# A change to a kernel

A Trainium2 kernel in raw Bass. Each change is traced through the code before it is run; then its result is given, and at the end why.

## The inputs

From the reference program:

~~~python
D_MODEL = 1024
BATCH = 1
SEQ = 256
DEPTH = 2
GRID_W = 64
CTX_LEN = 256
HEAD_DIM = 64
N_Q_HEADS = 8
N_KV_HEADS = 2
Q_PER_KV = N_Q_HEADS // N_KV_HEADS
D_ATTN = N_Q_HEADS * HEAD_DIM
D_KV = N_KV_HEADS * HEAD_DIM
WINDOW = 128
BLOCK = 128
ROPE_THETA = 10000.0
D_SSM = D_MODEL // 2
SSM_GROUP = 16
N_SSM_GROUPS = D_SSM // SSM_GROUP
SSM_STATE = 64
D_IN = D_ATTN + 2 * D_KV + D_SSM + 2 * D_MODEL
D_FF = 2816
N_EXPERTS = 8
TOP_K = 2
D_FF_EXPERT = 3584
N_DENSE = (DEPTH + 1) // 2
N_MOE = DEPTH // 2
RMS_EPS = 1e-6
NEG_INF = -1e30
kernel_name = 'hybrid_dit_window_gqa_s5_moe'
_drawn_inputs = setup_inputs
def setup_inputs(seed: int = 0) -> dict:
    key = jax.random.key(seed)
    ks = iter(jax.random.split(key, 40))
    f32 = jnp.float32
    def nrm(shape, s):
        return s * jax.random.normal(next(ks), shape, f32)
    D = D_MODEL
    G, P, H = N_SSM_GROUPS, SSM_STATE, SSM_GROUP
    n_idx = jnp.arange(P, dtype=f32)
    return {
        'x': nrm((BATCH, SEQ, D), 1.0),
        'c': nrm((BATCH, D), 1.0),
        'ctx': nrm((BATCH, CTX_LEN, D), 1.0),
        'c_ctx': nrm((D,), 1.0),
        'w_mod': nrm((DEPTH, D, 6 * D), 0.5 * D ** -0.5),
        'b_mod': nrm((DEPTH, 6 * D), 0.02),
        'norm_g': 1.0 + nrm((DEPTH, 4, D), 0.02),
        'w_in': nrm((DEPTH, D, D_IN), D ** -0.5),
        'attn_sink': nrm((DEPTH, N_Q_HEADS), 0.5),
        'ssm_a_re': -0.5 + nrm((DEPTH, 2, G, P), 0.01),
        'ssm_a_im': math.pi * n_idx + nrm((DEPTH, 2, G, P), 0.01),
        'ssm_log_dt': jax.random.uniform(next(ks), (DEPTH, 2, G), f32, math.log(1e-3), math.log(1e-1)),
        'ssm_b_re': nrm((DEPTH, 2, G, P, H), (2.0 * H) ** -0.5),
        'ssm_b_im': nrm((DEPTH, 2, G, P, H), (2.0 * H) ** -0.5),
        'ssm_c_re': nrm((DEPTH, 2, G, H, P), (2.0 * P) ** -0.5),
        'ssm_c_im': nrm((DEPTH, 2, G, H, P), (2.0 * P) ** -0.5),
        'ssm_d': nrm((DEPTH, D_SSM), 1.0),
        'w_glu': nrm((DEPTH, D_SSM, D_SSM), D_SSM ** -0.5),
        'b_glu': nrm((DEPTH, D_SSM), 0.02),
        'w_branch_attn': nrm((DEPTH, D_ATTN, D), D_ATTN ** -0.5),
        'w_branch_ssm': nrm((DEPTH, D_SSM, D), D_SSM ** -0.5),
        'w_out': nrm((DEPTH, D, D), D ** -0.5),
        'w_ffn_gate': nrm((N_DENSE, D, D_FF), D ** -0.5),
        'w_ffn_up': nrm((N_DENSE, D, D_FF), D ** -0.5),
        'w_ffn_down': nrm((N_DENSE, D_FF, D), D_FF ** -0.5),
        'w_router': nrm((N_MOE, D, N_EXPERTS), D ** -0.5),
        'b_router': nrm((N_MOE, N_EXPERTS), 0.01),
        'w_exp_gate': nrm((N_MOE, N_EXPERTS, D, D_FF_EXPERT), D ** -0.5),
        'w_exp_up': nrm((N_MOE, N_EXPERTS, D, D_FF_EXPERT), D ** -0.5),
        'w_exp_down': nrm((N_MOE, N_EXPERTS, D_FF_EXPERT, D), D_FF_EXPERT ** -0.5),
    }
def setup_inputs(seed=0):
    import zlib
    import numpy as np
    out = dict(_drawn_inputs(seed))
    spreads = {}
    factors = {'attn_sink': 8.0, 'ssm_a_re': 6.668, 'b_glu': 8.0, 'b_router': 4.232}
    for name, (base, spread) in spreads.items():
        noise = np.random.default_rng([zlib.crc32(name.encode()), seed]).standard_normal(out[name].shape)
        drawn = base * np.exp(spread * noise) if base else spread * noise
        out[name] = __import__('jax').numpy.asarray(drawn.astype(out[name].dtype))
    for name, factor in factors.items():
        out[name] = (out[name] * factor).astype(out[name].dtype)
    return out
~~~

## The kernel

This version passes the check below. Parts that the changes do not touch are left out, as marked.

~~~python
from contextlib import ExitStack
import numpy as np
import concourse.bass as bass
from concourse import mybir
F = mybir.dt.float32
R = mybir.dt.float32r
I32 = mybir.dt.int32
ACT = mybir.ActivationFunctionType
ALU = mybir.AluOpType
AX = mybir.AxisListType.X
P = 128
L = 2
D = 1024
KT = D // P
N = 512
TT = N // P
CTX = 256
# ... lines 18 to 22 left out
G = 32
H = 16
T = 8
# ... lines 26 to 29 left out
FC = 256
EPS = 1e-6
# ... lines 32 to 37 stand in the diff
INV_LN2 = 1.4426950408889634
def toks(l):
    return [0, 1, 2, 3] if l == 0 else [2, 3]
class Banks:
# ... lines 42 to 45 left out
    def begin(self, pe, key, bank, i=None, per=0):
        if self.uses[bank] > 0:
            pe.wait_ge(self.free[bank], self.uses[bank] if i is None else self.uses[bank] + i * per)
        self.uses[bank] += 1
        assert key not in self.emptied, key
        self.emptied[key] = (self.free[bank], self.uses[bank], per, bank)
    def end(self, ins, key, per=0):
        bank = self.emptied[key][3]
        self.fulls[bank] += 1
        ins.then_inc(self.full[bank], 1)
        self.filled[key] = (self.full[bank], self.fulls[bank], per)
    def end_unit(self, ins, key, unit, per=0):
        ins.then_inc(self.w_used, 1)
        self.filled[key] = (self.w_used, unit + 1, per)
    def wait(self, eng, key, i=None, turns_back=0):
        sem, count, per = self.filled[key]
        count -= turns_back * per
        eng.wait_ge(sem, count if i is None else count + i * per)
    def release(self, ins, key):
        ins.then_inc(self.emptied[key][0], 1)
    def released(self, eng, key, i=None, turns_back=0):
        sem, count, per, _ = self.emptied[key]
        count -= turns_back * per
        eng.wait_ge(sem, count if i is None else count + i * per)
# ... lines 70 to 81 left out
        for nb in range(12):
# ... lines 83 to 94 left out
        for nb in range(2):
            rows(("pa", l, nb), a["w_branch_attn"][l], 0, 4, nb * 512, 512)
            rows(("pb", l, nb), a["w_branch_ssm"][l], 0, 4, nb * 512, 512)
        for nb in range(2):
# ... lines 99 to 116 left out
EC = 512
# ... lines 118 to 129 left out
def build_program(nc, a, consts, out):
    units = weight_units(a)
    U = {u[0]: n for n, u in enumerate(units)}
# ... lines 133 to 137 left out
    with ctx:
# ... lines 139 to 143 left out
        def sb(name, shape, dt, at):
            return nc.alloc_sbuf_tensor_at(name, shape, dt, offset=at)
        r_raw, r_split = region(3 * 8192), region(3 * 16384)
        r_x, r_ht, r_ot = region(16384), region(32768), region(16384)
        r_gb, r_qk, r_qs = region(8192), region(12288), region(10240)
        r_uy, r_small, r_ring = region(8192), region(15104), region(10240)
# ... lines 150 to 152 left out
        X = sb("X", [P, TT, D], F, r_x)
        S = sb("ssm_state", [P, 2, G, C], F, r_x)
# ... lines 155 to 201 left out
        HTF = sb("HT_f32", [P, KT, CTX], F, r_uy)
        SIL = sb("silu", [P, 2, 512], F, r_uy)
        HF = sb("hidden_f", [P, 2, 512], F, r_uy + 4096)
        PW = sb("powers", [P, 2, T + 1, G], F, r_small)
        BB = sb("b_bar", [P, 2, G, H], F, r_small + 2304)
        CC = sb("c_mat", [P, 2, G, H], F, r_small + 2304 + 4096)
        A8 = sb("a_chunk", [P, 2, 2, G], F, r_small + 2304 + 8192)
        PG = sb("powers_in_out", [P, 2, 2, T, G], F, r_small + 11008)
        BT = sb("b_bar_tmp", [P, 2, 512], F, r_small + 11008)
        GP = sb("in_mats_pre", [P, 2, 4, P], F, r_qs + 4096)
        GT = sb("in_mats_t", [P, 2, 4, P], F, r_qs)
        DR = sb("ssm_skip", [H, G, H], F, r_qs + 8192)
        ZS = sb("zoh", [P, 16, G], F, r_ring + 8192)
        TM = sb("tmp", [P, 512], F, r_ring + 8192)
        CW = sb("cond_cols", [P, 2, KT, P], R, r_ring)
        STG = sb("stage", [P, 2, 512], F, r_ring)
        JUNK = sb("junk", [P, 2, D], F, r_ring)
# ... lines 219 to 226 stand in the diff
            size = 4 * int(np.prod(shape[1:]))
            t = sb(name, shape, dt, cur[0])
            cur[0] += (size + 31) // 32 * 32
            return t
        CT = small("consts", [P, 768 + 128])
        EYE = CT[:, 0:128]
# ... lines 233 to 241 left out
        SS = small("sumsq", [P, TT])
# ... lines 243 to 245 left out
        DTR = small("ssm_dt", [P, G])
        ARI = small("ssm_a_rows", [G, 2, P])
        ZI = small("zoh_int", [P, G], I32)
# ... lines 249 to 259 left out
        banks_t = [ctx.enter_context(nc.psum_tensor(f"bank{i}", [P, 512], F)) for i in range(8)]
# ... lines 261 to 271 left out
        banks = Banks(full, free, w_used)
        dve_step, act_step, pool_step = sem("dve_step"), sem("act_step"), sem("pool_step")
# ... lines 274 to 276 left out
        ld_cols, ld_x, ld_gb, cols_ready = sem("ld_cols"), sem("ld_x"), sem("ld_gb"), sem("cols_ready")
        sq_done, ms_ready, rt_done = sem("sq_done"), sem("ms_ready"), sem("rt_done")
        xn_ready, ht_hi, ht_ready = sem("xn_ready"), sem("ht_hi"), sem("ht_ready")
# ... lines 280 to 285 left out
        ld_ssm, ld_skip, ang_ready, sin_done = sem("ld_ssm"), sem("ld_skip"), sem("ang_ready"), sem("sin_done")
        prep_done, gp_ready, v_fwd = sem("prep_done"), sem("in_pre"), sem("v_fwd")
# ... lines 288 to 292 left out
        y_zero, x_new, x_stored = sem("y_zero"), sem("x_new"), sem("x_stored")
# ... lines 294 to 299 left out
        LD_SSM = 14 * 16
        xn_ready_at = {(0, 0): 4, (0, 1): 8, (1, 0): 12, (1, 1): 14}
        ht_ready_at = {(0, 0): 8, (0, 1): 16, (1, 0): 24, (1, 1): 32}
        att_items = lambda l: [(t, h) for t in toks(l) for h in range(NH)]
        att_base = [0, 4 * NH]
        norm_no = {(0, 0): 0, (0, "r0"): 1, (0, 1): 2, (0, "r1"): 3, (1, 0): 4, (1, "r0"): 5, (1, 1): 6, (1, "r1"): 7}
        x_new_at = {(0, 0): 4, (0, 1): 8, (1, 0): 10, (1, 1): 12}
        ld_x_at = {(0, 0): 32, (0, 1): 64, (0, 2): 64, (1, 0): 64, (1, 1): 80, (1, 2): 80}
# ... lines 308 to 314 left out
        def _(pe):
            def unit(key):
                n = U[key]
# ... lines 318 to 320 left out
            def mm3(outp, lhs, rhs, start, stop):
                for j, (x, w) in enumerate(MM3):
                    ins = nc.tensor.matmul(outp, lhs(x, w), rhs(x, w), start=start and j == 0, stop=stop and j == 2)
# ... lines 324 to 329 stand in the diff
            banks.end(nc.tensor.transpose(bank(6)[:, 0:16], CV[:, :], EYE[0:16, 0:16]), "cond")
# ... lines 331 to 336 stand in the diff
                        if hf == 0:
                            banks.begin(pe, key, nb % 4)
# ... lines 339 to 341 left out
                        if hf == 1:
                            banks.end_unit(ins, key, U[("mod", l, nb, hf)])
# ... lines 344 to 349 left out
            def norm(l, n, tiles):
                pe.wait_ge(xn_ready, xn_ready_at[(l, n)])
                for k in range(KT):
                    key = ("norm", l, n, k)
                    b = 6 + k % 2
                    banks.begin(pe, key, b)
                    for t in tiles:
                        ins = nc.tensor.transpose(bank(b)[:, t * P:(t + 1) * P], YA[:, t, k * P:(k + 1) * P], EYE)
                    banks.end(ins, key)
# ... lines 359 to 377 left out
            def inproj(l):
                pe.wait_ge(ht_ready, ht_ready_at[(l, 0)])
# ... lines 380 to 413 left out
            def attention(l):
# ... lines 415 to 445 left out
                def pv(i):
# ... lines 447 to 458 left out
                    if h == NH - 1:
                        banks.end(ins, key)
                n = len(items)
                for i in range(n + 3):
                    if i < n:
                        scores(i)
                    if 2 <= i < n + 2:
# ... lines 466 to 482 stand in the diff
                    b = 6 + q % 2
                    s = q // 2
                    banks.begin(pe, ("uc", l, q), b)
                    for g in range(8):
                        gl = (8 * q + g) % 16
                        ins = nc.tensor.transpose(bank(b)[:, g * C:(g + 1) * C],
                                                  UP[s * C:(s + 1) * C, gl, :, :].rearrange("p t h -> p (t h)"),
                                                  EYE[s * C:(s + 1) * C, s * C:(s + 1) * C])
                    banks.end(ins, ("uc", l, q))
# ... lines 492 to 571 left out
            def merge(l):
# ... lines 573 to 592 left out
                for nb in range(2):
                    for hf in range(2):
                        w = unit(("out", l, nb, hf))
                        for t in toks(l):
                            key = ("out", l, nb, t)
                            if hf == 0:
                                banks.begin(pe, key, t)
# ... lines 600 to 602 left out
                            if hf == 1 and t == 3:
                                banks.end_unit(ins, key, U[("out", l, nb, hf)])
                            elif hf == 1:
                                banks.end(ins, key)
                            elif t == 3:
                                ins.then_inc(w_used, 1)
# ... lines 609 to 614 stand in the diff
                            b = (4 if kind == "g" else 6) + f
                            key = ("f" + kind, c, f)
                            banks.begin(pe, key, b)
# ... lines 618 to 620 left out
                            if f == 0:
                                banks.end(ins, key)
# ... lines 623 to 721 left out
            def router():
# ... lines 723 to 740 left out
                banks.end(ins, "rank")
                for nb in (1, 0):
                    banks.begin(pe, ("ye0", nb), nb, None, MOE_USES[nb])
                    ins = nc.tensor.matmul(bank(nb)[:, :], PUT[:, 0, :], YA[:, 2, nb * 512:(nb + 1) * 512],
                                           start=True, stop=True)
# ... lines 746 to 752 stand in the diff
                ssm_in(l)
# ... lines 754 to 758 left out
                norm(l, 1, toks(l))
                if l == 0:
                    pe.wait_ge(ht_ready, ht_ready_at[(l, 1)])
# ... lines 762 to 770 left out
        def _(act):
            chain = Chain(act, act_step)
            rounded = [0]
            def round_to(n, i=None, past=0):
                last = NU + past if i is None else EUNITS + 3
                while rounded[0] <= min(n, last - 1):
                    u = rounded[0]
                    full_u = u if i is None else NU + u
                    slot = full_u % 3
                    if i is None:
                        act.wait_ge(w_landed[slot], 16 * (u // 3 + 1))
                        if u >= 3:
                            act.wait_ge(w_used, u - 2)
                    else:
                        act.wait_ge(w_landed[slot], 16 * (full_u // 3 + 1) + i * (16 * EUNITS // 3))
                        act.wait_ge(w_used, full_u - 2 + i * EUNITS)
                    nc.scalar.activation(split[:, slot, 0, :], raw[:, slot, :], ACT.Copy).then_inc(w_round, 1)
                    rounded[0] += 1
            banks.wait(act, "cond")
            banks.release(nc.scalar.activation(CF[:, :], banks_t[6][:, 0:16], ACT.Silu), "cond")
            banks.released(act, "cond")
# ... lines 792 to 798 stand in the diff
                k = norm_no[(l, n)]
                nc.scalar.nop().then_inc(sq_done, 1)
                act.wait_ge(ms_ready, k + 1)
                a0, a1 = tiles[0], tiles[-1] + 1
                nc.scalar.activation(RS[:, a0:a1], RS[:, a0:a1], ACT.Sqrt).then_inc(rt_done, 1)
            def norm_hi(l, n, c0):
                for k in range(KT):
                    banks.released(act, ("norm", l, n, k))
                    nc.scalar.activation(HT[:, 0, k, c0:N], TN[:, k % 2, c0:N], ACT.Copy).then_inc(ht_hi, 1)
            def square_sums(l, n, src, tiles):
                for t in tiles:
                    y = src[:, t - 2 if (l, n) == (1, "r1") else t, :]
                    chain(nc.scalar.activation(JUNK[:, t % 2, :], y, ACT.Square, accum_out=SS[:, t:t + 1]))
                nc.scalar.nop().then_inc(sq_done, 1)
                act.wait_ge(ms_ready, norm_no[(l, n)] + 1)
                a0, a1 = tiles[0], tiles[-1] + 1
                nc.scalar.activation(RS[:, a0:a1], RS[:, a0:a1], ACT.Sqrt).then_inc(rt_done, 1)
            def store_x(l, n):
                tiles = toks(l)
                act.wait_ge(x_new, x_new_at[(l, n)])
                if (l, n) == (1, 1):
                    for t in (2, 3):
                        act.dma_start(out[0, (t - 2) * P:(t - 1) * P, :], X[:, t, :]).then_inc(out_stored, 16)
                    act.wait_ge(out_stored, 32)
                elif (l, n) == (0, 1):
# ... lines 824 to 832 stand in the diff
                round_to(U[("kv", l)] + 2)
                for t in range(4):
                    banks.wait(act, ("kv", l, t))
                    nc.scalar.activation(V[:, t, :], banks_t[t][:, P:2 * P], ACT.Copy).then_inc(v_ready, 1)
                round_to(U[("u", l, 1)] + 2)
                for t in range(4):
# ... lines 839 to 841 left out
                    elif l > 0:
# ... lines 843 to 981 left out
                norm(l, 1, toks(l))
                if l == 0:
                    norm_hi(l, 1, c0)
                def ffn():
# ... lines 986 to 991 stand in the diff
                                if c > 0:
                                    banks.released(act, ("fu", c - 1, f))
                                banks.release(nc.scalar.activation(SIL[:, f, :], banks_t[4 + f][:, :], ACT.Silu), ("fg", c, f))
                        elif kind == "u":
# ... lines 996 to 1000 left out
                    act.wait_ge(w_used, U[("d", DFF // FC - 1)] + 1)
# ... lines 1002 to 1059 left out
        def _(dve):
# ... lines 1061 to 1063 left out
            def split_to(n, i=None, past=0):
                last = NU + past if i is None else EUNITS + 3
                while split_n[0] <= min(n, last - 1):
# ... lines 1067 to 1070 left out
                    V_.tensor_tensor(split[:, slot, 1, :], raw[:, slot, :], split[:, slot, 0, :].bitcast(F),
                                     ALU.subtract).then_inc(w_split, 1)
                    split_n[0] += 1
            def lo(out_, src, hi, sem=None):
                ins = V_.tensor_tensor(out_, src, hi.bitcast(F), ALU.subtract)
                return ins.then_inc(sem, 1) if sem is not None else ins
            V_.memset(CW[:, :, :, :].bitcast(F), 0.0).then_inc(cond_zero, 1)
# ... lines 1078 to 1083 stand in the diff
                for nb in range(12):
                    m = 12 * l + nb
                    split_to(U[("mod", l, nb, 1)] + 2)
                    banks.wait(dve, ("mod", l, nb))
# ... lines 1088 to 1090 left out
                    banks.release(V_.tensor_tensor(st, banks_t[nb % 4][0:2, :], BM[:, l, nb * 512:(nb + 1) * 512], ALU.add),
                                  ("mod", l, nb))
                    if nb // 2 in (2, 5):
                        j = nb // 2 // 3
# ... lines 1095 to 1177 stand in the diff
                banks.released(dve, ("cols", l))
                for s in range(2):
# ... lines 1180 to 1183 left out
            def rstd(l, n, tiles):
                k = norm_no[(l, n)]
                a0, a1 = tiles[0], tiles[-1] + 1
                dve.wait_ge(sq_done, k + 1)
                V_.tensor_scalar(RS[:, a0:a1], SS[:, a0:a1], 1.0 / D, EPS, ALU.mult, ALU.add).then_inc(ms_ready, 1)
                dve.wait_ge(rt_done, k + 1)
                chain(V_.reciprocal(RS[:, a0:a1], RS[:, a0:a1]))
            def norm(l, n, tiles):
                rstd(l, n, tiles)
                for t in tiles:
                    V_.tensor_scalar(YA[:, t, :], X[:, t, :], RS[:, t:t + 1], None, ALU.mult).then_inc(xn_ready, 1)
                for k in range(KT):
                    key = ("norm", l, n, k)
                    b = banks_t[6 + k % 2]
                    banks.wait(dve, key)
                    kk = ht_ready_at[(l, n)] - 8 + k
                    if kk >= 2 and (l, n) != (1, 1):
                        dve.wait_ge(ht_ready, kk - 1)
                    dst = (lambda s: HTF[:, k, :]) if (l, n) == (1, 1) else (lambda s: TN[:, k % 2, s * CTX:(s + 1) * CTX])
                    for s in sorted({t // 2 for t in tiles}):
                        c = s * 32 + 16 * n + k
                        ins = V_.tensor_scalar(dst(s), b[:, s * CTX:(s + 1) * CTX], AF[:, s, n, k:k + 1],
                                               COLS[:, c:c + 1], ALU.mult, ALU.add)
                    banks.release(ins, key)
                    if (l, n) != (1, 1) and k > 0:
                        norm_lo(l, n, k - 1, tiles[0] * P)
                if (l, n) != (1, 1):
                    norm_lo(l, n, KT - 1, tiles[0] * P)
            def norm_lo(l, n, k, a0):
                banks.released(dve, ("norm", l, n, k))
                dve.wait_ge(ht_hi, ht_ready_at[(l, n)] - 8 + k + 1)
                lo(HT[:, 1, k, a0:N], TN[:, k % 2, a0:N], HT[:, 0, k, a0:N], ht_ready)
            def rope(src, dst, nh, t, key, done):
# ... lines 1217 to 1220 left out
                t0 = TM[:, 0:nh * 32].rearrange("p (a b c) -> p a b c", b=shape[2], c=32)
                t1 = TM[:, 256:256 + nh * 32].rearrange("p (a b c) -> p a b c", b=shape[2], c=32)
# ... lines 1223 to 1229 left out
                V_.tensor_tensor(dst(1), dst(1), t1, ALU.add).then_inc(done, 1)
# ... lines 1231 to 1328 left out
            def ssm_out(l):
                dve.wait_ge(ld_skip, 16 * (l + 1))
                chain(V_.tensor_tensor(DR[:, :, :], DR[:, :, :], EYE[0:H, 0:H].unsqueeze(1).broadcast_to([H, G, H]), ALU.mult))
                for q in range(9):
                    if q < 8:
# ... lines 1334 to 1344 left out
                        V_.tensor_tensor(o[1], o[1], tm, ALU.subtract).then_inc(h_ready, 1)
# ... lines 1346 to 1397 left out
            def residual(l, n):
                rstd(l, f"r{n}", toks(l))
                dve.wait_ge(ld_gb, 32 * (2 * l + n + 1))
                dve.wait_ge(ld_x, ld_x_at[(l, n + 1)])
                for t in toks(l):
                    y = YA[:, t - 2 if (l, n) == (1, 1) else t, :]
                    chain(V_.scalar_tensor_tensor(y, y, RS[:, t:t + 1], GB[:, t // 2, :], ALU.mult, ALU.mult))
                    V_.tensor_tensor(X[:, t, :], X[:, t, :], y, ALU.add).then_inc(x_new, 1)
                dve.wait_ge(x_new, x_new_at[(l, n)])
            def ffn():
# ... lines 1408 to 1413 stand in the diff
                            banks.wait(dve, ("fu", c, f))
                            if 2 * c + f >= 2:
                                dve.wait_ge(hc_ready, 2 * c + f - 1)
                            banks.release(V_.tensor_tensor(HF[:, f, :], banks_t[6 + f][:, :], SIL[:, f, :], ALU.mult),
# ... lines 1418 to 1421 left out
                    elif kind == "d":
# ... lines 1423 to 1434 left out
            def picks(dst, j, sem, gates=None):
# ... lines 1436 to 1529 left out
            def plan():
# ... lines 1531 to 1545 left out
                for k in range(MAXB - NE):
# ... lines 1547 to 1551 left out
                    for src, dst in rows:
                        chain(V_.tensor_tensor(OV[:, 3, :], OV[:, 2, :], src, ALU.mult))
                        chain(V_.tensor_reduce(dst, OV[:, 3, :], AX, ALU.add))
                    chain(V_.tensor_scalar(SLOT[:, :, b:b + 1], SLOT[:, :, b:b + 1], -float(P), None, ALU.add))
                chain(V_.memset(SLOT[:, :, MAXB:MAXB + 1], -1.0))
                chain(V_.memset(GB_[:, :, MAXB:MAXB + 1], 0.0))
# ... lines 1558 to 1564 stand in the diff
                ssm_in(l)
                split_to(U[("gate", l, 7)] + 2)
# ... lines 1567 to 1570 left out
                split_to(U[("out", l, 1, 1)] + 2)
                residual(l, 0)
                norm(l, 1, toks(l))
# ... lines 1574 to 1596 left out
                dve.nop().then_inc(ya_done, 1)
                residual(l, 1)
        @block.gpsimd
        def _(pool):
            pool.dma_start(CT[:, :], consts[:, 0:896]).then_inc(ld_const, 16)
            pool.dma_start(CV[8:16, :], a["c"].rearrange("b (k p) -> (b k) p", p=P)).then_inc(ld_cond, 16)
            pool.dma_start(CV[0:8, :], a["c_ctx"].rearrange("(k p) -> k p", p=P)).then_inc(ld_cond, 16)
            for s in range(2):
# ... lines 1605 to 1614 stand in the diff
                        pool.dma_start(BI[h, r, :, :], a[name][l, d].rearrange("g p h -> p g h")).then_inc(ld_ssm, 16)
# ... lines 1616 to 1628 stand in the diff
                    gates_seen = 0
                    for m in range(12 * L):
# ... lines 1631 to 1634 left out
                        else:
                            banks.released(pool, ("mod", ll, nb))
                        pool.dma_start(modrow[ll, :, nb * 512:(nb + 1) * 512], MS[:, m % 2, :]).then_inc(mod_stored[m % 2], 16)
                    for x in range(2):
                        pool.wait_ge(mod_stored[x], 16 * 6 * L)
# ... lines 1640 to 1645 left out
                pool.dma_start(SK[:, :], a["attn_sink"][l].partition_broadcast(P)).then_inc(ld_sink, 16)
                for x in range(2):
                    pool.wait_ge(u_stored[x], 32 * (l + 1))
                pool.wait_ge(prep_done, l + 1)
# ... lines 1650 to 1653 left out
                for s in range(2):
                    h = slice(64 * s, 64 * s + 64)
                    nc.gpsimd.tensor_copy(UP[h, :, :, :].rearrange("p g t h -> p t g h"),
                                          UU[h, :, :].rearrange("p t (g h) -> p t g h", g=H)).then_inc(u_grouped, 1)
# ... lines 1658 to 1667 left out
                for c in range(1, C - 1):
# ... lines 1669 to 1671 left out
                    nc.gpsimd.tensor_tensor(m0, A8[:, 0, :, :], state, ALU.mult).then_inc(pool_step, 1)
                    nc.gpsimd.tensor_tensor(m1, A8[:, 1, :, :], state[:, ::-1, :], ALU.mult).then_inc(pool_step, 1)
# ... lines 1674 to 1680 left out
                for half in range(l, 2):
                    low = S[64:P, :, :, 32 * half:32 * half + 16]
                    high = S[64:P, :, :, 32 * half + 16:32 * half + 32]
                    for dst, src in ((REV[64:P], low), (low, high[:, :, :, ::-1]), (high, REV[64:P][:, :, :, ::-1])):
                        nc.gpsimd.tensor_copy(dst, src).then_inc(pool_step, 1)
# ... lines 1686 to 1688 left out
                pool.nop().then_inc(rec_done, 1)
# ... lines 1690 to 1692 left out
                for ft in range(8):
                    if ft >= 2:
                        pool.wait_ge(m_f, 8 * l + ft - 1)
                    elif ft == 0:
# ... lines 1697 to 1699 left out
                for n_ in range(2):
                    if n_ == 0:
# ... lines 1702 to 1707 stand in the diff
                    if (l, n_) == (0, 0):
                        pool.dma_start(X[:, 0:2, :], a["ctx"][0].rearrange("(t p) d -> p t d", p=P)).then_inc(ld_x, 16)
                        pool.dma_start(X[:, 2:4, :], a["x"][0].rearrange("(t p) d -> p t d", p=P)).then_inc(ld_x, 16)
                    elif (l, n_) == (1, 0):
                        pool.dma_start(X[:, 2:4, :], xscr[CTX:N, :].rearrange("(t p) d -> p t d", p=P)).then_inc(ld_x, 16)
                    elif (l, n_) == (1, 1):
                        pool.dma_start(TAB[:, :, :], consts[:, 896:1152].rearrange("p (a b) -> p a b", a=2)).then_inc(ld_tab, 16)
        @block.sync
        def _(sp):
            loaded = [0]
            def load_to(n):
                while loaded[0] <= min(n, NU - 1):
# ... lines 1720 to 1722 left out
                    _, src, nk, ncol = units[u]
                    sp.dma_start(raw[:, u % 3, :].rearrange("p (a n) -> p a n", a=nk), src).then_inc(w_landed[u % 3], 16)
# ... lines 1725 to 1737 left out
            sp.dma_start(BR[:, :], a["b_router"][0].partition_broadcast(P)).then_inc(ld_wr, 16)
# ... lines 1739 to 1741 left out
            def load_unit(n, expert, i):
# ... lines 1743 to 1747 left out
                if kind == "d":
                    src = w[c * EC + h * 256:c * EC + (h + 1) * 256, :]
                else:
                    src = w[h * 512:(h + 1) * 512, c * EC:(c + 1) * EC]
                nk = 2 if kind == "d" else 4
                sp.dma_start(raw[:, slot, :].rearrange("p (a n) -> p a n", a=nk),
                             src.rearrange("(a p) n -> p a n", p=P)).then_inc(w_landed[slot], 16)
# ... lines 1755 to 1771 left out
    before = (np.arange(P)[:, None] < np.arange(P)[None, :]).astype(f)
# ... lines 1773 to 1796 left out
~~~

## The check

Each version is built for the chip and then run in the instruction-level simulator with its race detector on. The run must end, and the outputs must be finite and agree with the reference within bounds. A version can fail by a data race, a semaphore race, a deadlock, NaN or inf, wrong values, a read of memory that it has not written, or a refusal by the build. The simulator fills memory that was never written with NaN and refuses most reads of bytes that still belong to an earlier tile.

## Change 1, to the kernel above

~~~diff
--- before.py
+++ after.py
@@ -32,6 +32,9 @@
 NEG = -(2.0 ** 103)
 MM3 = ((0, 0), (0, 1), (1, 0))
 TWO_PI = 6.283185307179586
+PREP_PARTS = 13
+PREP_SIN = 5
+PREP0, PREP1 = 9, 6
 PI_PARTS = (6.28125, 0.0019353071693331003, 1.0253131677018246e-11)
 ROUND = 12582912.0
 LN2 = (0.693359375, -2.1219444005469057e-4)
@@ -219,8 +222,8 @@
         TN = sb("norm_tmp", [P, 2, 512], F, r_ring + 4096)
         SGT = sb("glu_sig", [P, 2, 512], F, r_ring)
         SF = sb("ssm_out_f", [P, 2, 512], F, r_ring + 4096)
-        CI = sb("c_rows", [P, 2, 4, 2, 64], F, r_uy)
-        BI = sb("b_rows", [P, 2, G, H], F, r_uy + 4096)
+        CI_ = [sb(f"c_rows{l}", [P, 2, 4, 2, 64], F, (r_uy, r_ring)[l]) for l in range(L)]
+        BI_ = [sb(f"b_rows{l}", [P, 2, G, H], F, (r_uy, r_ring)[l] + 4096) for l in range(L)]
         names = iter(range(10 ** 6))
         cur = [r_const]
         def small(name, shape, dt=F):
@@ -324,6 +327,17 @@
                 return ins
             def bank(i):
                 return banks_t[i]
+            def ssm_prep(l):
+                pe.wait_ge(ld_ssm, LD_SSM * (l + 1))
+                for r in range(2):
+                    banks.begin(pe, ("arow", l, r), 6 + r)
+                    banks.end(nc.tensor.transpose(bank(6 + r)[:, 0:G], ARI[:, r, :], EYE[0:G, 0:G]), ("arow", l, r))
+                for r in range(2):
+                    banks.begin(pe, ("crow", l, r), 4 + r)
+                    for b in range(4):
+                        ins = nc.tensor.transpose(bank(4 + r)[:, b * P:(b + 1) * P],
+                                                  CI_[l][:, r, b, :, :].rearrange("p a b -> p (a b)"), EYE)
+                    banks.end(ins, ("crow", l, r))
             pe.wait_ge(ld_const, 16)
             pe.wait_ge(ld_cond, 32)
             banks.begin(pe, "cond", 6)
@@ -331,6 +345,8 @@
             pe.wait_ge(cond_ready, 1)
             for l in range(L):
                 for nb in range(12):
+                    if (l, nb) == (0, PREP0 - 1):
+                        ssm_prep(0)
                     key = ("mod", l, nb)
                     for hf in range(2):
                         w = unit(("mod", l, nb, hf))
@@ -466,17 +482,6 @@
                         turn(i - 2)
                     if i >= 3:
                         pv(i - 3)
-            def ssm_prep(l):
-                pe.wait_ge(ld_ssm, LD_SSM * (l + 1))
-                for r in range(2):
-                    banks.begin(pe, ("arow", l, r), 6 + r)
-                    banks.end(nc.tensor.transpose(bank(6 + r)[:, 0:G], ARI[:, r, :], EYE[0:G, 0:G]), ("arow", l, r))
-                for r in range(2):
-                    banks.begin(pe, ("crow", l, r), 4 + r)
-                    for b in range(4):
-                        ins = nc.tensor.transpose(bank(4 + r)[:, b * P:(b + 1) * P],
-                                                  CI[:, r, b, :, :].rearrange("p a b -> p (a b)"), EYE)
-                    banks.end(ins, ("crow", l, r))
             def ssm_in(l):
                 pe.wait_ge(u_grouped, 2 * (l + 1))
                 for q in range(4):
@@ -609,6 +614,8 @@
             def ffn():
                 base = U[("g", 0)]
                 for n, (kind, c) in enumerate(ffn_order(DFF // FC)):
+                    if n == PREP1:
+                        ssm_prep(1)
                     w = unit((kind, c))
                     if kind in "gu":
                         for f in range(2):
@@ -746,7 +753,6 @@
                 banks.end(ins, ("ye0", 0), MOE_FULLS[0])
                 gather("ga0")
             for l in range(L):
-                ssm_prep(l)
                 columns(l)
                 norm(l, 0, range(4))
                 inproj(l)
@@ -792,7 +798,14 @@
             act.wait_ge(cond_zero, 1)
             nc.scalar.activation(CW[:, 0, :, 0:2], CF[:, :].rearrange("p (s k) -> p k s", s=2), ACT.Copy)\
                 .then_inc(cond_hi, 1)
-            round_to(U[("mod", L - 1, 11, 1)] + 2)
+            def sines(l):
+                act.wait_ge(ang_ready, l + 1)
+                nc.scalar.activation(ZS[:, 7, :], ZS[:, 6, :], ACT.Sin)
+                nc.scalar.activation(ZS[:, 8, :], ZS[:, 6, :], ACT.Sin, scale=0.5).then_inc(sin_done, 1)
+            for m in range(12 * L):
+                round_to(U[("mod", m // 12, m % 12, 1)] + 2)
+                if m == PREP0 + PREP_SIN:
+                    sines(0)
             def norm(l, n, tiles):
                 for t in tiles:
                     chain(nc.scalar.activation(JUNK[:, t % 2, :], X[:, t, :], ACT.Square, accum_out=SS[:, t:t + 1]))
@@ -824,9 +837,6 @@
                     act.dma_start(xscr.rearrange("(t p) d -> p t d", p=P), X[:, :, :]).then_inc(x_stored, 16)
             for l in range(L):
                 c0 = 0 if l == 0 else CTX
-                act.wait_ge(ang_ready, l + 1)
-                nc.scalar.activation(ZS[:, 7, :], ZS[:, 6, :], ACT.Sin)
-                nc.scalar.activation(ZS[:, 8, :], ZS[:, 6, :], ACT.Sin, scale=0.5).then_inc(sin_done, 1)
                 act.wait_ge(ld_x, ld_x_at[(l, 0)])
                 norm(l, 0, list(range(4)))
                 norm_hi(l, 0, 0)
@@ -986,6 +996,8 @@
                     base = U[("g", 0)]
                     for n, (kind, c) in enumerate(ffn_order(DFF // FC)):
                         round_to(base + n + 2)
+                        if n == PREP1 + PREP_SIN:
+                            sines(1)
                         if kind == "g":
                             for f in range(2):
                                 banks.wait(act, ("fg", c, f))
@@ -1078,6 +1090,98 @@
             dve.wait_ge(cond_zero, 1)
             dve.wait_ge(cond_hi, 1)
             lo(CW[:, 1, :, 0:2], CF[:, :].rearrange("p (s k) -> p k s", s=2), CW[:, 0, :, 0:2], cond_ready)
+            def Z(k):
+                return ZS[:, k, :]
+            def cmul(ore, oim, ar, ai, br, bi, t0, t1):
+                chain(V_.tensor_tensor(t0, ai, bi, ALU.mult))
+                chain(V_.tensor_tensor(ore, ar, br, ALU.mult))
+                chain(V_.tensor_tensor(t1, ai, br, ALU.mult))
+                chain(V_.tensor_tensor(oim, ar, bi, ALU.mult))
+                chain(V_.tensor_tensor(ore, ore, t0, ALU.subtract))
+                chain(V_.tensor_tensor(oim, oim, t1, ALU.add))
+            def exact_exp(dst, src, stage):
+                if stage == 0:
+                    chain(V_.tensor_scalar(Z(11), src, -87.0, 88.0, ALU.max, ALU.min))
+                    chain(V_.tensor_scalar(Z(12), Z(11), INV_LN2, ROUND, ALU.mult, ALU.add))
+                    chain(V_.tensor_scalar(Z(12), Z(12), -ROUND, None, ALU.add))
+                    for part in LN2:
+                        chain(V_.scalar_tensor_tensor(Z(11), Z(12), -part, Z(11), ALU.mult, ALU.add))
+                    chain(V_.tensor_scalar(Z(13), Z(11), 1.0 / 7, 1.0, ALU.mult, ALU.add))
+                else:
+                    for j in range(6, 0, -1):
+                        chain(V_.scalar_tensor_tensor(Z(13), Z(13), 1.0 / j, Z(11), ALU.mult, ALU.mult))
+                        chain(V_.tensor_scalar(Z(13), Z(13), 1.0, None, ALU.add))
+                    chain(V_.tensor_scalar(ZI[:, :], Z(12), 127.0, 8388608.0, ALU.add, ALU.mult))
+                    chain(V_.tensor_tensor(dst, Z(13), ZI[:, :].bitcast(F), ALU.mult))
+            def ssm_prep(l, part):
+                BI = BI_[l]
+                if part == 0:
+                    dve.wait_ge(ld_ssm, LD_SSM * (l + 1))
+                    for r in range(2):
+                        banks.wait(dve, ("arow", l, r))
+                        banks.release(V_.tensor_copy(Z(r), banks_t[6 + r][:, 0:G]), ("arow", l, r))
+                        banks.released(dve, ("arow", l, r))
+                    for r in range(2):
+                        banks.wait(dve, ("crow", l, r))
+                        ins = V_.tensor_scalar(CC[:, r, :, :].rearrange("p a b -> p (a b)"), banks_t[4 + r][:, :],
+                                               1.0 if r == 0 else -1.0, None, ALU.mult)
+                        banks.release(ins, ("crow", l, r))
+                        banks.released(dve, ("crow", l, r))
+                elif part == 1:
+                    exact_exp(Z(2), DTR[:, :], 0)
+                elif part == 2:
+                    exact_exp(Z(2), DTR[:, :], 1)
+                elif part == 3:
+                    chain(V_.tensor_tensor(Z(3), Z(0), Z(2), ALU.mult))
+                    exact_exp(Z(4), Z(3), 0)
+                elif part == 4:
+                    exact_exp(Z(4), Z(3), 1)
+                elif part == 5:
+                    chain(V_.tensor_tensor(Z(5), Z(1), Z(2), ALU.mult))
+                    chain(V_.tensor_scalar(Z(10), Z(5), 1.0 / TWO_PI, ROUND, ALU.mult, ALU.add))
+                    chain(V_.tensor_scalar(Z(10), Z(10), -ROUND, None, ALU.add))
+                    chain(V_.tensor_copy(Z(6), Z(5)))
+                    for piece in PI_PARTS:
+                        chain(V_.scalar_tensor_tensor(Z(6), Z(10), -piece, Z(6), ALU.mult, ALU.add))
+                    V_.tensor_scalar(Z(6), Z(6), 3.1415925, -3.1415925, ALU.min, ALU.max).then_inc(ang_ready, 1)
+                elif part == 6:
+                    dve.wait_ge(sin_done, l + 1)
+                    chain(V_.tensor_tensor(Z(9), Z(8), Z(8), ALU.mult))
+                    chain(V_.tensor_scalar(Z(9), Z(9), -2.0, 1.0, ALU.mult, ALU.add))
+                    chain(V_.memset(PW[:, 0, 0, :], 1.0))
+                    chain(V_.memset(PW[:, 1, 0, :], 0.0))
+                    chain(V_.tensor_tensor(PW[:, 0, 1, :], Z(4), Z(9), ALU.mult))
+                    chain(V_.tensor_tensor(PW[:, 1, 1, :], Z(4), Z(7), ALU.mult))
+                    chain(V_.tensor_tensor(Z(10), Z(0), Z(0), ALU.mult))
+                    chain(V_.tensor_tensor(Z(11), Z(1), Z(1), ALU.mult))
+                    chain(V_.tensor_tensor(Z(10), Z(10), Z(11), ALU.add))
+                    chain(V_.reciprocal(Z(10), Z(10)))
+                elif part == 7:
+                    chain(V_.tensor_scalar(Z(11), PW[:, 0, 1, :], -1.0, None, ALU.add))
+                    chain(V_.tensor_scalar(Z(12), Z(1), -1.0, None, ALU.mult))
+                    cmul(Z(13), Z(14), Z(11), PW[:, 1, 1, :], Z(0), Z(12), Z(3), Z(5))
+                    chain(V_.tensor_tensor(Z(13), Z(13), Z(10), ALU.mult))
+                    chain(V_.tensor_tensor(Z(14), Z(14), Z(10), ALU.mult))
+                elif part == 8:
+                    wide = lambda z: z.unsqueeze(2).broadcast_to([P, G, H])
+                    t0, t1 = (BT[:, r, :].rearrange("p (g h) -> p g h", g=G) for r in range(2))
+                    cmul(BB[:, 0, :, :], BB[:, 1, :, :], wide(Z(13)), wide(Z(14)), BI[:, 0, :, :], BI[:, 1, :, :], t0, t1)
+                elif part < 12:
+                    n = k = 2 ** (part - 9)
+                    b = lambda r: PW[:, r, k:k + 1, :].broadcast_to([P, n, G])
+                    tmp = [BT[:, r, 0:n * G].rearrange("p (t g) -> p t g", t=n) for r in range(2)]
+                    cmul(PW[:, 0, k + 1:k + n + 1, :], PW[:, 1, k + 1:k + n + 1, :], PW[:, 0, 1:n + 1, :],
+                         PW[:, 1, 1:n + 1, :], b(0), b(1), *tmp)
+                else:
+                    f, w = slice(0, 64), slice(64, P)
+                    for r in range(2):
+                        chain(V_.tensor_copy(PG[f, 0, r, :, :], PW[f, r, 7::-1, :]))
+                        chain(V_.tensor_copy(PG[w, 0, r, :, :], PW[w, r, 0:8, :]))
+                        chain(V_.tensor_copy(PG[f, 1, r, :, :], PW[f, r, 1:9, :]))
+                        chain(V_.tensor_copy(PG[w, 1, r, :, :], PW[w, r, 8:0:-1, :]))
+                        chain(V_.tensor_copy(A8[:, 0, r, :], PW[:, 0, 8, :]))
+                    chain(V_.tensor_scalar(A8[:, 1, 0, :], PW[:, 1, 8, :], -1.0, None, ALU.mult))
+                    V_.tensor_copy(A8[:, 1, 1, :], PW[:, 1, 8, :]).then_inc(prep_done, 1)
             dve.wait_ge(ld_const, 16)
             dve.wait_ge(ld_bm, 64)
             for l in range(L):
@@ -1095,83 +1199,8 @@
                         banks.released(dve, ("mod", l, nb))
                         V_.tensor_tensor(st, st, NG[:, l, j, (nb % 2) * 512:(nb % 2 + 1) * 512], ALU.mult)\
                             .then_inc(mod_row, 1)
-            def Z(k):
-                return ZS[:, k, :]
-            def exact_exp(dst, src):
-                chain(V_.tensor_scalar(Z(11), src, -87.0, 88.0, ALU.max, ALU.min))
-                chain(V_.tensor_scalar(Z(12), Z(11), INV_LN2, ROUND, ALU.mult, ALU.add))
-                chain(V_.tensor_scalar(Z(12), Z(12), -ROUND, None, ALU.add))
-                for part in LN2:
-                    chain(V_.scalar_tensor_tensor(Z(11), Z(12), -part, Z(11), ALU.mult, ALU.add))
-                chain(V_.tensor_scalar(Z(13), Z(11), 1.0 / 7, 1.0, ALU.mult, ALU.add))
-                for j in range(6, 0, -1):
-                    chain(V_.scalar_tensor_tensor(Z(13), Z(13), 1.0 / j, Z(11), ALU.mult, ALU.mult))
-                    chain(V_.tensor_scalar(Z(13), Z(13), 1.0, None, ALU.add))
-                chain(V_.tensor_scalar(ZI[:, :], Z(12), 127.0, 8388608.0, ALU.add, ALU.mult))
-                chain(V_.tensor_tensor(dst, Z(13), ZI[:, :].bitcast(F), ALU.mult))
-            def cmul(ore, oim, ar, ai, br, bi, t0, t1):
-                chain(V_.tensor_tensor(t0, ai, bi, ALU.mult))
-                chain(V_.tensor_tensor(ore, ar, br, ALU.mult))
-                chain(V_.tensor_tensor(t1, ai, br, ALU.mult))
-                chain(V_.tensor_tensor(oim, ar, bi, ALU.mult))
-                chain(V_.tensor_tensor(ore, ore, t0, ALU.subtract))
-                chain(V_.tensor_tensor(oim, oim, t1, ALU.add))
-            def ssm_prep(l):
-                dve.wait_ge(ld_ssm, LD_SSM * (l + 1))
-                for r in range(2):
-                    banks.wait(dve, ("arow", l, r))
-                    banks.release(V_.tensor_copy(Z(r), banks_t[6 + r][:, 0:G]), ("arow", l, r))
-                    banks.released(dve, ("arow", l, r))
-                for r in range(2):
-                    banks.wait(dve, ("crow", l, r))
-                    ins = V_.tensor_scalar(CC[:, r, :, :].rearrange("p a b -> p (a b)"), banks_t[4 + r][:, :],
-                                           1.0 if r == 0 else -1.0, None, ALU.mult)
-                    banks.release(ins, ("crow", l, r))
-                    banks.released(dve, ("crow", l, r))
-                exact_exp(Z(2), DTR[:, :])
-                chain(V_.tensor_tensor(Z(3), Z(0), Z(2), ALU.mult))
-                exact_exp(Z(4), Z(3))
-                chain(V_.tensor_tensor(Z(5), Z(1), Z(2), ALU.mult))
-                chain(V_.tensor_scalar(Z(10), Z(5), 1.0 / TWO_PI, ROUND, ALU.mult, ALU.add))
-                chain(V_.tensor_scalar(Z(10), Z(10), -ROUND, None, ALU.add))
-                chain(V_.tensor_copy(Z(6), Z(5)))
-                for part in PI_PARTS:
-                    chain(V_.scalar_tensor_tensor(Z(6), Z(10), -part, Z(6), ALU.mult, ALU.add))
-                V_.tensor_scalar(Z(6), Z(6), 3.1415925, -3.1415925, ALU.min, ALU.max).then_inc(ang_ready, 1)
-                dve.wait_ge(sin_done, l + 1)
-                chain(V_.tensor_tensor(Z(9), Z(8), Z(8), ALU.mult))
-                chain(V_.tensor_scalar(Z(9), Z(9), -2.0, 1.0, ALU.mult, ALU.add))
-                chain(V_.memset(PW[:, 0, 0, :], 1.0))
-                chain(V_.memset(PW[:, 1, 0, :], 0.0))
-                chain(V_.tensor_tensor(PW[:, 0, 1, :], Z(4), Z(9), ALU.mult))
-                chain(V_.tensor_tensor(PW[:, 1, 1, :], Z(4), Z(7), ALU.mult))
-                chain(V_.tensor_tensor(Z(10), Z(0), Z(0), ALU.mult))
-                chain(V_.tensor_tensor(Z(11), Z(1), Z(1), ALU.mult))
-                chain(V_.tensor_tensor(Z(10), Z(10), Z(11), ALU.add))
-                chain(V_.reciprocal(Z(10), Z(10)))
-                chain(V_.tensor_scalar(Z(11), PW[:, 0, 1, :], -1.0, None, ALU.add))
-                chain(V_.tensor_scalar(Z(12), Z(1), -1.0, None, ALU.mult))
-                cmul(Z(13), Z(14), Z(11), PW[:, 1, 1, :], Z(0), Z(12), Z(3), Z(5))
-                chain(V_.tensor_tensor(Z(13), Z(13), Z(10), ALU.mult))
-                chain(V_.tensor_tensor(Z(14), Z(14), Z(10), ALU.mult))
-                wide = lambda z: z.unsqueeze(2).broadcast_to([P, G, H])
-                t0, t1 = (BT[:, r, :].rearrange("p (g h) -> p g h", g=G) for r in range(2))
-                cmul(BB[:, 0, :, :], BB[:, 1, :, :], wide(Z(13)), wide(Z(14)), BI[:, 0, :, :], BI[:, 1, :, :], t0, t1)
-                for k in (1, 2, 4):
-                    n = k
-                    b = lambda r: PW[:, r, k:k + 1, :].broadcast_to([P, n, G])
-                    tmp = [BT[:, r, 0:n * G].rearrange("p (t g) -> p t g", t=n) for r in range(2)]
-                    cmul(PW[:, 0, k + 1:k + n + 1, :], PW[:, 1, k + 1:k + n + 1, :], PW[:, 0, 1:n + 1, :],
-                         PW[:, 1, 1:n + 1, :], b(0), b(1), *tmp)
-                f, w = slice(0, 64), slice(64, P)
-                for r in range(2):
-                    chain(V_.tensor_copy(PG[f, 0, r, :, :], PW[f, r, 7::-1, :]))
-                    chain(V_.tensor_copy(PG[w, 0, r, :, :], PW[w, r, 0:8, :]))
-                    chain(V_.tensor_copy(PG[f, 1, r, :, :], PW[f, r, 1:9, :]))
-                    chain(V_.tensor_copy(PG[w, 1, r, :, :], PW[w, r, 8:0:-1, :]))
-                    chain(V_.tensor_copy(A8[:, 0, r, :], PW[:, 0, 8, :]))
-                chain(V_.tensor_scalar(A8[:, 1, 0, :], PW[:, 1, 8, :], -1.0, None, ALU.mult))
-                V_.tensor_copy(A8[:, 1, 1, :], PW[:, 1, 8, :]).then_inc(prep_done, 1)
+                    if 0 <= m - PREP0 < PREP_PARTS:
+                        ssm_prep(0, m - PREP0)
             def columns(l):
                 banks.wait(dve, ("cols", l))
                 banks.release(V_.tensor_copy(COLS[:, :], banks_t[7][:, 0:100]), ("cols", l))
@@ -1408,6 +1437,8 @@
                 base = U[("g", 0)]
                 for n, (kind, c) in enumerate(ffn_order(DFF // FC)):
                     split_to(base + n + 2)
+                    if 0 <= n - PREP1 < PREP_PARTS:
+                        ssm_prep(1, n - PREP1)
                     if kind == "u":
                         for f in range(2):
                             banks.released(dve, ("fg", c, f))
@@ -1558,7 +1589,6 @@
                 chain(V_.tensor_scalar(PLAN[:, 1 + MAXB:16], PLAN[:, 1:5], 0.0, None, ALU.mult))
                 V_.tensor_copy(PLANI[:, :], PLAN[:, :]).then_inc(plan_ready, 1)
             for l in range(L):
-                ssm_prep(l)
                 columns(l)
                 norm(l, 0, list(range(4)))
                 inproj(l)
@@ -1605,10 +1635,10 @@
                 pool.dma_start(BM[s:s + 1, :, :], a["b_mod"].unsqueeze(0)).then_inc(ld_bm, 16)
                 pool.dma_start(NG[s:s + 1, :, :, :], a["norm_g"][:, 1::2, :].unsqueeze(0)).then_inc(ld_bm, 16)
             def ssm_loads(l):
-                if l > 0:
-                    pool.wait_ge(x_new, x_new_at[(0, 1)])
+                CI, BI = CI_[l], BI_[l]
                 for d in range(2):
                     h = slice(64 * d, 64 * d + 64)
+                    pool.dma_start(DTR[h, :], a["ssm_log_dt"][l, d].partition_broadcast(64)).then_inc(ld_ssm, 16)
                     for r, name in enumerate(("ssm_a_re", "ssm_a_im")):
                         pool.dma_start(ARI[:, r, h], a[name][l, d]).then_inc(ld_ssm, 16)
                     for r, name in enumerate(("ssm_b_re", "ssm_b_im")):
@@ -1616,13 +1646,10 @@
                     for r, name in enumerate(("ssm_c_re", "ssm_c_im")):
                         pool.dma_start(CI[:, r, :, d, :], a[name][l, d].rearrange("(b g) h p -> (g h) b p", g=8))\
                             .then_inc(ld_ssm, 16)
+            ssm_loads(0)
             for l in range(L):
-                for d in range(2):
-                    if l > 0 and d == 0:
-                        pool.wait_ge(x_new, x_new_at[(0, 1)])
-                    pool.dma_start(DTR[64 * d:64 * d + 64, :], a["ssm_log_dt"][l, d].partition_broadcast(64))\
-                        .then_inc(ld_ssm, 16)
-                ssm_loads(l)
+                if l > 0:
+                    pool.wait_ge(x_new, x_new_at[(0, 1)])
                 if l == 0:
                     pool.dma_start(X[:, 0:2, :], a["ctx"][0].rearrange("(t p) d -> p t d", p=P)).then_inc(ld_x, 16)
                     pool.dma_start(X[:, 2:4, :], a["x"][0].rearrange("(t p) d -> p t d", p=P)).then_inc(ld_x, 16)
@@ -1702,6 +1729,9 @@
                         pool.wait_ge(m_ready, 8 * (l + 1))
                     else:
                         pool.wait_ge(x_new, x_new_at[(l, 0)])
+                        if l == 0:
+                            pool.wait_ge(ht_ready, ht_ready_at[(0, 1)])
+                            ssm_loads(1)
                     for s in range(2):
                         pool.dma_start(GB[:, s, :], modrow[l, s, (3 * n_ + 2) * D:(3 * n_ + 3) * D].partition_broadcast(P))\
                             .then_inc(ld_gb, 16)
~~~

### Trace

**Step 1, hunks in order.**
- Constants: `PREP_PARTS` 13, `PREP_SIN` 5, `PREP0` 9, `PREP1` 6.
- `CI`/`BI` become per-layer lists: layer 0 in `r_uy`, layer 1 in `r_ring`.
- PE: `ssm_prep` (banks 6, 7, 4, 5) is defined earlier. It is called before mod 8 of layer 0 and before FFN item 6, and is removed from the layer loop.
- ACT: the single `round_to` over all mods becomes a loop of 24. `sines(0)` comes at m = 14 and `sines(1)` at FFN item 11. The `ang_ready` wait and the two Sines leave the layer loop.
- DVE: prep is cut into 13 parts, run after mods 9 to 21 and at FFN items 6 to 18. `exact_exp` is split in two.
- Pool: `ssm_loads(0)` comes first, and `ssm_loads(1)` follows `x_new` 4 and `ht_ready` 16. The DTR loads move inside.

**Step 2, sizes and load counts.** `CI` takes 2·4·2·64·4 = 4096 bytes and `BI` takes 2·32·16·4 = 4096. In `r_ring` they cover 0..8192, and `ZS` (16·32·4 = 2048) covers 8192..10240, which is exactly the region. Each `ssm_loads` call issues per direction 1 DTR, 2 a, 2 b and 2 c, so 14 DMAs and 224 increments. That equals `LD_SSM = 14 * 16`.

**Step 3, is the layer 0 prep free to overlap the mods?** `CW` is 2·8·128·4 = 8192 bytes at `r_ring`, so `ZS` at +8192 is clear of it. Mods use banks `nb % 4`; prep uses 4 to 7. Bank 6 held "cond", and `begin` waits for its release by the Silu. `MS`, `BM` and `NG` are placed in left-out lines, so nothing is claimed about them against `r_small`.

**Step 4, can the layer 0 schedule hang?** PE issues the transposes before mod 8 and needs only `ld_ssm` 224 and `free[6]` 1. DVE takes part 0 after mod 9. DVE part 5 follows mod 14 and raises `ang_ready` to 1. ACT at m = 14 has already rounded through `U[("mod",1,2,1)] + 2` before `sines(0)` waits, so PE has rounded weights for mod 14. DVE part 6 at m = 15 waits `sin_done` 1; ACT raises it before its rounding for m = 15. No cycle appears.

**Step 5, can the layer 1 schedule hang?** At item 6 PE needs banks 4 to 7 released for items up to 5. ACT and DVE do that in iterations up to 5. DVE part 0 runs at the head of iteration 6, after `split_to(base + 8)`. Rounding unit base + 8 needs `w_used` base + 6, that is, units up to base + 5. Part 5 (n = 11) pairs with `sines(1)` (n = 11), and part 6 (n = 12) waits `sin_done` 2. This terminates too.

**Step 6, are the layer 1 loads into the ring ordered?** Before them the ring holds `JUNK` and `TN`. Pool waits `ht_ready` 16, which the last `norm_lo(0,1,7)` raises after `dve.wait_ge(ht_hi, ...)`. ACT's `TN` reads and its earlier `JUNK` writes therefore precede. After the FFN, `JUNK` is written by `square_sums`. PE's `CI_[1]` reads end at item 6 and DVE's `BI_[1]` read is part 8 at item 14. ACT's later `banks.released(act, ("fu", c - 1, f))` waits come after those DVE instructions in DVE's FIFO. `DTR` and `ARI` are single, but layer 0's readers precede `x_new` 4. `A8` is rewritten only after pool itself issued the loads that gate it, past its own recursion.

**Step 7, the semaphores raised earlier.** `ang_ready`, `sin_done` and `prep_done` reach 2 only after `ssm_loads(1)`, which pool issues after its own `prep_done` 1 wait. The threshold 1 waits cannot be met by layer 1 increments.

**Step 8, which orders went with the removed ACT wait?** The old ACT stream was `round_to(...)`, `act.wait_ge(ang_ready, 1)`, Sines, `act.wait_ge(ld_x, 32)`, `norm(0, 0)`. The old `ang_ready` came from DVE after all 24 mods had passed `banks.wait(dve, ("mod", l, nb))`, so after PE's last mod matmul. In the new stream `ang_ready` 1 is met at mod 14. After m = 23 ACT goes straight to the `ld_x` wait and then `chain(nc.scalar.activation(JUNK[:, t % 2, :], X[:, t, :], ACT.Square, ...))`.

`JUNK` is `[P, 2, D]` F at `r_ring`, 8192 bytes: precisely the bytes of `CW`. `CW` holds the condition columns, prepared before PE's `cond_ready` wait. The matmul lines of the mod loop are left out, but `CW` is what `cond_ready` announces.

**Step 9, does another line hold ACT back until PE has finished with `CW`?** Call the last mod unit u* = `U[("mod",1,11,1)]`; it is 47 if the 48 mod units come first. `round_to(u* + 2)` ends with unit 49, whose wait is `act.wait_ge(w_used, u - 2)`, value 47. That covers units 0 to 46; unit 47 itself is not covered. Its landing wait, `w_landed[1]`, counts a load into the slot last held by unit 46, so it does not speak of unit 47's matmuls either.

`ld_x` 32 comes from pool's two X loads, queued after `ssm_loads(0)` and before the mod stores, so it is met early. `Chain` follows ACT's own `act_step`. No DVE or PE completion after mod 23 is awaited before the Square.

PE's unit 47 matmuls also need `w_split` for that unit from DVE, which is interleaved with prep parts, so they may well be late. The Trainium skill's overview says engines run in parallel and synchronize only through semaphores, and that unsynchronized access to one memory is a hazard. Here ACT writes `r_ring` 0..4096 (t = 0) and 4096..8192 (t = 1) while PE may read `CW` for mod (1, 11). No printed line closes this.

**Step 10, remaining places.** The pieces of `cmul` and `exact_exp` keep their operands and `chain`. The values `Z(11)` to `Z(13)`, which are among those that cross parts, meet no other printed writer in the mod loop. Part 11 gives n = 4, and the powers reach index 8 as before.

**Step 11, weighing.** Deadlock, counts and space close. The unordered pair is ACT's `JUNK` write in `norm(0, 0)` against PE's `CW` reads for the last mod unit, opened by moving the `ang_ready` wait to m = 14. It comes early, before any output, and the race detector should report it. The forecast is a data race.

Verdict before the run: it fails with a data race (chance of passing: 7 in 100).

### Result

The version failed with a data race.

~~~text
RaceCondition: Single-core race (core 0)
WRITE(junk_116) without proper synchronization with prior op READ(cond_cols_114) which is PE instruction #577, but this WRITE is only synchronized with PE instructions through #575.
Prior Instruction I-799 :  PE Matmult out=[dt.float32@bank3_set:[[512, 128], [1, 512]]] in=[dt.float32r@split_50_set+10240:[[12288, 128], [1, 512]], dt.float32r@cond_cols_114_set+512:[[2048, 128], [1, 128]]] start_tensor_calc=False stop_tensor_calc=False tile_size=(128, 128) tile_position=(0, 0) 
Current Instruction I-7827 : ACT Activation wait:S[ld_x]>=32 out=[dt.float32@junk_116_set:[[2048, 128], [1, 1024]], dt.float32@sumsq_130_set:[[4, 128], [1, 1]]] in=[dt.float32@X_51_set:[[4096, 128], [1, 1024]], 0, 1, 0] func=ActivationFunctionType.Square  update:S[act_step]++1
~~~

## Trying a fix

Step 9 found it: the message's Square write to `junk` waits only for `ld_x` 32, while PE instruction #577, in bank3, still reads `cond_cols`; ACT is synchronized through #575. A repair must make ACT await the last mod unit's own `w_used` increment before `norm(0, 0)`.

~~~diff
--- before.py
+++ after.py
@@ -807,4 +807,5 @@
                 if m == PREP0 + PREP_SIN:
                     sines(0)
+            act.wait_ge(w_used, U[("mod", L - 1, 11, 1)] + 1)
             def norm(l, n, tiles):
                 for t in tiles:
~~~

PE raises `w_used` in queue order, and the last mod unit's increment stands on its final matmul, so the wait covers every `CW` read before `JUNK` is written. ACT has already rounded that unit and issued `sines(0)`, so PE and DVE need nothing further from it and no cycle arises. No space changes. The remaining risk is a hidden overlap in `r_small`, whose users are partly left out, or in layer 1's ring loads. Chance of passing: 82 in 100.

The patched version passed the check.

The pass confirms that the added wait closes the reported pair and that no other fault hidden behind it fails the check; the patched version was not run on a chip. The wait asks for the last mod unit alone, so it cures the race without surplus order. It keeps the moved prep. The try said that a repair must await this `w_used` increment, which is too strict: a wait for DVE's release of the last mod's bank, or another place for `JUNK`, would also keep the bytes safe. That the increment stands on the unit's final matmul rests on left-out lines of the mod loop; the pass agrees with it. The printed code shows no second place to mend.

## Why change 1 failed

The rule is that ACT may write `JUNK` over `CW` only after it has awaited PE's last read of those bytes; it follows from the two tensors' shared place at `r_ring`. Before the change, the `ang_ready` wait in ACT's layer loop gave that order, because DVE raised the semaphore after all 24 mods. After the change DVE raises it in part 5, after mod 14, so the same wait no longer speaks of the mods that follow.

A chip could give wrong values: the Trainium skill's overview says engines synchronize only through semaphores, so late matmuls could read squares as condition columns (not run).

The trace in hindsight. The forecast was right. Step 9 decided it, after step 8 listed the wait that left ACT's layer loop. Both hold against the message and the code. Recounted: 14·16 = 224, unit 49 in slot 1 with unit 46, part 8 at item 14, powers to index 8. Step 8 rested on left-out matmul lines for the `CW` reads; the message settles that doubt. Step 11 misplaces the opening when it names the move of the `ang_ready` wait: a wait placed earlier still precedes the Square, and the order was lost because DVE's increment moved to before the later mods. Steps 3 and 10 left unseen users of `r_small` and unseen writers of `ZS` open; the patched version keeps that prep placement and passes the check. No second fault was named, and none showed.

To carry over. When the increment that a wait counts moves earlier in its producer's stream, list every later instruction of the waiting engine whose order rested on that wait, and recount what the remaining waits cover. A slot-reuse wait such as `w_used` at `u - 2` can leave the last unit's reads of a shared region open.
